# A change to a kernel

A Trainium2 kernel in Tile for eight cores. Each change is traced through the code before it is run; then its result is given, and at the end why.

## The inputs

From the reference program:

~~~python
D_MODEL = 1024
BATCH = 1
SEQ = 512
DEPTH = 1
CTX_LEN = 256
GRID_W = 64
CHUNK = 64
EPS = 1e-6
RET_HEADS = 4
RET_DK = 256
RET_DV = 512
RET_QK = RET_HEADS * RET_DK
RET_V = RET_HEADS * RET_DV
ROPE_THETA = 10000.0
ROPE_FREQS = RET_DK // 4
SSD_INNER = 2 * D_MODEL
SSD_HEADDIM = 64
SSD_HEADS = SSD_INNER // SSD_HEADDIM
SSD_GROUPS = 8
SSD_HPG = SSD_HEADS // SSD_GROUPS
SSD_STATE = 128
SSD_BC = SSD_GROUPS * SSD_STATE
SSD_CONV_W = 5
SSD_CONV_DIM = SSD_INNER + 2 * SSD_BC
SSD_NORM_GROUP = SSD_INNER // SSD_GROUPS
N_BRANCH = 2
IN_SIZES = (RET_QK, RET_QK, RET_V, RET_V, SSD_INNER, SSD_CONV_DIM, 2 * SSD_HEADS, N_BRANCH * D_MODEL)
IN_OFFSETS = tuple(int(o) for o in np.cumsum(IN_SIZES)[:-1])
IN_DIM = int(sum(IN_SIZES))
kernel_name = 'hybrid_retention_ssd_dit_layer'
_first_inputs = setup_float32
~~~

The reference program's inputs, by name, type and shape, before any split over the cores:

~~~text
x: bfloat16 [1, 512, 1024]
c: bfloat16 [1, 1024]
ctx: bfloat16 [1, 256, 1024]
c_ctx: bfloat16 [1024]
w_mod: bfloat16 [1, 1024, 3072]
b_mod: bfloat16 [1, 3072]
norm_pre_w: bfloat16 [1, 1024]
norm_post_w: bfloat16 [1, 1024]
w_in: bfloat16 [1, 1024, 14400]
ret_decay: bfloat16 [1, 2, 4]
ret_gn_w: bfloat16 [1, 2048]
ssd_conv_w: bfloat16 [1, 5, 4096]
ssd_conv_b: bfloat16 [1, 4096]
ssd_dt_bias: bfloat16 [1, 2, 32]
ssd_a_log: bfloat16 [1, 2, 32]
ssd_D: bfloat16 [1, 32]
ssd_norm_w: bfloat16 [1, 2048]
w_ret_o: bfloat16 [1, 2048, 1024]
w_ssd_o: bfloat16 [1, 2048, 1024]
w_out: bfloat16 [1, 1024, 1024]
~~~

## The kernel

This version passes the check below.

~~~python
import numpy as np
import ml_dtypes
import concourse.bass as bass
import concourse.tile as tile
from concourse import mybir
from concourse.libnrt import (
    PhysicalAddress,
    get_dma_mask_from_physical,
    logical_to_physical_core_id,
)
from concourse.kernels.custom_comms.mesh import (
    tile_mesh_allgather_device,
    tile_mesh_alltoall_device,
)
A8 = ("core_a", "core_b", "hbm")
GROUPS = [list(range(8))]
BF = mybir.dt.bfloat16
F32 = mybir.dt.float32
AF = mybir.ActivationFunctionType
ALU = mybir.AluOpType
EPS = 1e-6
def input_shard_spec():
    return {
        "w_mod": (None, None, A8),
        "b_mod": (None, A8),
        "ret_decay": (None, None, ("core_a", "core_b")),
        "ret_gn_w": (None, A8),
        "ssd_dt_bias": (None, None, A8),
        "ssd_a_log": (None, None, A8),
        "ssd_D": (None, A8),
        "ssd_norm_w": (None, A8),
    }
def rope_tables():
    t = np.arange(512)
    inv = 10000.0 ** (-np.arange(64, dtype=np.float64) / 64)
    ang = np.concatenate(
        [np.outer(inv, t // 64), np.outer(inv, t % 64)], axis=0
    )
    return np.concatenate([np.cos(ang), np.sin(ang)], axis=1).astype(ml_dtypes.bfloat16)
def kernel(tc, ins, outs):
    nc = tc.nc
    V, S, G, T, SP = nc.vector, nc.scalar, nc.gpsimd, nc.tensor, nc.sync
    out = outs[0]
    rope_dram = nc.inline_tensor(rope_tables(), name="rope_table")
    with tc.sbuf_pool(name="sb", bufs=1) as sb, tc.psum_pool(
        name="ps", bufs=1
    ) as pp:
        def sbt(shape, dt, name, bufs=1, tag=None):
            return sb.tile(shape, dt, name=name, tag=tag or name, bufs=bufs)
        def pst(name, dt=F32, cols=512):
            return pp.tile([128, cols], dt, name=name, tag="pj", bufs=5)
        def psx(name, dt=F32, cols=512):
            return pp.tile([128, cols], dt, name=name, tag="px", bufs=3)
        loads = {}
        def gate(load, *after):
            for a in after:
                tc.add_manual_dep(load.ins, a.ins.name, mybir.DependencyInfo(mybir.DependencyClass.Sync, mybir.DependencyReason.DATA), reason="load order")
            return load
        E = mybir.EngineType
        order = tc.manual_schedule(engines={E.PE, E.Activation, E.DVE, E.SP})
        order.__enter__()
        warm = sbt([128, 1], F32, "warm")
        V.memset(warm[:], 0.0)
        rowsa = sbt([16, 128], BF, "rowsa")
        rowsm = sbt([3, 128], BF, "rowsm")
        rowsb = sbt([8, 128], BF, "rowsb")
        rowsc = sbt([12, 128], BF, "rowsc")
        wmod = sbt([128, 8, 384], BF, "wmod", tag="w2")
        xl = sbt([128, 4, 1024], BF, "xl", tag="w0")
        xc = sbt([128, 2, 1024], BF, "xc", tag="zg")
        cwb = sbt([6, 4096], BF, "cwb", tag="w3")
        bcb = sbt([128, 22], BF, "bcb")
        wx = sbt([128, 8, 512], BF, "wx", tag="w1")
        wv = sbt([128, 8, 264], BF, "wv")
        wdt = sbt([128, 8, 64], BF, "wdt")
        xlv = ins["x"][0].rearrange("(a p) d -> p a d", p=128)
        xcv = ins["ctx"][0].rearrange("(a p) d -> p a d", p=128)
        win = ins["w_in"][0].rearrange("(k p) n -> p k n", p=128)
        wmv = ins["w_mod"][0].rearrange("(k p) n -> p k n", p=128)
        for k in range(4):
            SP.dma_start(out=wmod[:, 2 * k : 2 * k + 2], in_=wmv[:, 2 * k : 2 * k + 2])
        S.dma_start(out=rowsa[0:8, :], in_=ins["c"].rearrange("o (a p) -> (o a) p", p=128))
        S.activation(warm[:], warm[:], AF.Tanh)
        S.dma_start(out=rowsa[8:16, :], in_=ins["c_ctx"].rearrange("(a p) -> a p", p=128))
        S.dma_start(out=rowsm[:], in_=ins["b_mod"].rearrange("o (b p) -> (o b) p", p=128))
        S.dma_start(out=xl[:, 0, :], in_=xlv[:, 0, :])
        SP.dma_start(out=xl[:, 1, :], in_=xlv[:, 1, :])
        S.dma_start(out=xl[:, 2, :], in_=xlv[:, 2, :])
        SP.dma_start(out=xl[:, 3, :], in_=xlv[:, 3, :])
        pidt, pidv, pid = T.partition_id(), V.partition_id(), SP.partition_id()
        head = pid // 2
        par = pid % 2
        part = pidt % 2
        headv = pidv // 2
        onesf = sbt([128, 128], F32, "onesf")
        V.memset(onesf[:], 1.0)
        idf = sbt([128, 128], F32, "idf")
        def sel(o, op, sign):
            G.affine_select(out=o[:], in_=onesf[:], pattern=[[-sign, 128]], compare_op=op, fill=0.0, base=0, channel_multiplier=sign)
        sel(idf, ALU.is_equal, 1)
        onesb = sbt([128, 512], BF, "onesb", tag="kperm0")
        V.memset(onesb[:], 1.0)
        ident = sbt([128, 128], BF, "ident")
        V.tensor_copy(ident[:], idf[:])
        negh = sbt([128, 8], F32, "negh")
        V.memset(negh[:], -0.5)
        epsc = sbt([128, 2], F32, "epsc")
        V.memset(epsc[:, 0:1], EPS)
        V.memset(epsc[:, 1:2], 4 * EPS)
        G.dma_start(out=rowsb[:], in_=ins["norm_pre_w"].rearrange("o (a p) -> (o a) p", p=128))
        G.dma_start(out=cwb[0:5, :], in_=ins["ssd_conv_w"][0])
        G.dma_start(out=cwb[5:6, :], in_=ins["ssd_conv_b"][:, :])
        ssq = sbt([128, 2, 6], F32, "ssq")
        sqj = sbt([128, 1024], BF, "sqj", tag="ssrc")
        sqj2 = sbt([128, 1024], BF, "sqj2", tag="srcv")
        rst = sbt([128, 6], F32, "rst")
        diag = sbt([128, 6, 128], BF, "diag")
        hl = sbt([128, 8, 512], BF, "hl")
        hc = sbt([128, 8, 256], BF, "hc")
        scl = sbt([128, 8, 2], F32, "scl")
        def rows_sq(t):
            src = xl[:, t, :] if t < 4 else xc[:, t - 4, :]
            S.activation(sqj[:, 0:512], src[:, 0:512], AF.Square, accum_out=ssq[:, 0, t : t + 1])
            V.scalar_tensor_tensor(sqj2[:, 0:512], src[:, 512:1024], 1.0, src[:, 512:1024], ALU.mult, ALU.mult, accum_out=ssq[:, 1, t : t + 1])
            V.tensor_scalar(ssq[:, 1, t : t + 1], ssq[:, 1, t : t + 1], 1.0 / 1024, EPS, ALU.mult, ALU.add)
        def rows_sqrt(t):
            S.activation(rst[:, t : t + 1], ssq[:, 0, t : t + 1], AF.Sqrt, bias=ssq[:, 1, t : t + 1], scale=1.0 / 1024)
        def rows_diag(a, n=1):
            V.reciprocal(rst[:, a : a + n], rst[:, a : a + n])
            for t in range(a, a + n):
                V.tensor_scalar(diag[:, t, :], ident[:], rst[:, t : t + 1], None, ALU.mult)
        def htr(d, src, n, o):
            p = psx("phl", F32, 128 * n)
            for t in range(n):
                T.matmul(p[:, 128 * t : 128 * t + 128], src[:, t, 128 * d : 128 * d + 128], diag[:, o + t, :], start=True, stop=True)
            return p
        def hev(d, p, dst, c):
            if d % 2 == 0:
                V.tensor_scalar(dst[:, d, :], p[:], scl[:, d, c : c + 1], modv[:, d, c : c + 1], ALU.mult, ALU.add)
            else:
                S.activation(dst[:, d, :], p[:], AF.Identity, bias=modv[:, d, c : c + 1], scale=scl[:, d, c : c + 1])
        pr1 = psx("pr1", BF, 64)
        T.transpose(pr1[:, 0:16], rowsa[:], ident[0:16, 0:16])
        scb = sbt([128, 2, 8], BF, "scb")
        th = sbt([128, 16], F32, "th")
        S.activation(th[:], pr1[:, 0:16], AF.Tanh, scale=0.5)
        S.activation(warm[:], epsc[:, 0:1], AF.Sqrt)
        V.scalar_tensor_tensor(scb[:].rearrange("p a b -> p (a b)"), th[:], 1.0, pr1[:, 0:16], ALU.add, ALU.mult)
        pxl = [pst(f"pxl{ct}") for ct in range(2)]
        warmp = pxl[1]
        def warm_pe(n):
            for i in range(n):
                T.matmul(warmp[:], onesb[:, 0:128], onesb[:], start=True, stop=True)
        warm_pe(3)
        pm = psx("pm", F32, 8)
        for b in range(3):
            for k in range(8):
                T.matmul(pm[:, 2 * b : 2 * b + 2], wmod[:, k, 128 * b : 128 * b + 128], scb[:, :, k], start=(k == 0), stop=(k == 7))
        pr1b = psx("pr1b", BF, 64)
        T.transpose(pr1b[:, 0:3], rowsm[:], ident[0:3, 0:3])
        v1b = sbt([128, 11], F32, "v1b")
        V.tensor_copy(v1b[:, 0:3], pr1b[:, 0:3])
        mods = sbt([128, 3, 2], F32, "mods")
        modi = V.scalar_tensor_tensor(mods[:], pm[:, 0:6].rearrange("p (a b) -> p a b", b=2), 0.5, v1b[:, 0:3].unsqueeze(2).to_broadcast([128, 3, 2]), ALU.mult, ALU.add)
        moda = sbt([128, 8, 6], F32, "moda")
        tile_mesh_allgather_device(tc, moda[:], mods[:].rearrange("p a b -> p (a b)"), "R p f -> S p R f", replica_groups=GROUPS, stream="mod")
        modv = moda[:].rearrange("p r (b c) -> p (r b) c", c=2)
        lastsend = [modi]
        modtrig = tc.last_collective.last_trigger
        queue = []
        def load(o, i, depth=2):
            d = SP.dma_start(out=o, in_=i)
            if len(queue) < depth:
                gate(d, lastsend[0])
            else:
                gate(d, queue[-depth])
            queue.append(d)
        for k in range(4):
            gate(SP.dma_start(out=wx[:, 2 * k : 2 * k + 2, 0:256], in_=win[:, 2 * k : 2 * k + 2, bass.ds(pid * 256 + 8192, 256)]), modi)
        for t in range(2):
            SP.dma_start(out=xc[:, t, :], in_=xcv[:, t, :])
        load(wx[:, :, 256:384], win[:, :, bass.ds(pid * 128 + 10240, 128)], 4)
        load(wx[:, :, 384:512], win[:, :, bass.ds(pid * 128 + 11264, 128)], 4)
        SP.dma_start(out=bcb[:, 0:8], in_=ins["ssd_dt_bias"].rearrange("o a b -> (o a b)").partition_broadcast(128))
        SP.dma_start(out=bcb[:, 8:16], in_=ins["ssd_a_log"].rearrange("o a b -> (o a b)").partition_broadcast(128))
        load(wdt[:], win[:, :, 12288:12352], 4)
        load(wv[:, :, 0:256], win[:, :, bass.ds(pid * 256 + 2048, 256)], 4)
        SP.dma_start(out=bcb[:, 16:20], in_=ins["ssd_D"].rearrange("o a -> (o a)").partition_broadcast(128))
        SP.dma_start(out=bcb[:, 20:22], in_=ins["ret_decay"].rearrange("o a b -> (o a b)").partition_broadcast(128))
        wkq = sbt([128, 2, 8, 256], BF, "wkq", tag="w3")
        wk, wq = wkq[:, 0], wkq[:, 1]
        load(wk, win[:, :, bass.ds(head * 256 + 1024, 256)], 4)
        load(wq, win[:, :, bass.ds(head * 256, 256)], 4)
        rope = sbt([128, 2, 256], BF, "rope", tag="rsrc")
        load(rope[:], rope_dram[:, :].rearrange("p (a t) -> p a t", a=2)[:, :, bass.ds(par * 256, 256)], 4)
        wzg = sbt([128, 8, 512], BF, "wzg")
        load(wzg[:, :, 0:256], win[:, :, bass.ds(pid * 256 + 6144, 256)], 4)
        load(wzg[:, :, 256:512], win[:, :, bass.ds(pid * 256 + 4096, 256)], 4)
        SP.dma_start(out=rowsc[0:8, :], in_=ins["norm_post_w"].rearrange("o (a p) -> (o a) p", p=128))
        SP.dma_start(out=rowsc[8:10, :], in_=ins["ret_gn_w"].rearrange("o (a p) -> (o a) p", p=128))
        SP.dma_start(out=rowsc[10:12, :], in_=ins["ssd_norm_w"].rearrange("o (a p) -> (o a) p", p=128))
        wgt = sbt([128, 8, 256], BF, "wgt")
        load(wgt[:, :, 0:128], win[:, :, bass.ds(pid * 128 + 12352, 128)], 4)
        load(wgt[:, :, 128:256], win[:, :, bass.ds(pid * 128 + 13376, 128)], 4)
        wso = sbt([128, 16, 1024], BF, "wso")
        wsov = ins["w_ssd_o"][0].rearrange("(k p) n -> p k n", p=128)
        wrov = ins["w_ret_o"][0].rearrange("(k p) n -> p k n", p=128)
        wov = ins["w_out"][0].rearrange("(k p) n -> p k n", p=128)
        for i in range(8):
            load(wso[:, 2 * i : 2 * i + 2, :], wsov[:, 2 * i : 2 * i + 2, :])
        pr1d = psx("pr1d", BF, 64)
        T.transpose(pr1d[:, 0:8], rowsb[:], ident[0:8, 0:8])
        V.tensor_copy(v1b[:, 3:11], pr1d[:, 0:8])
        ph = {d: (psx if d < 3 else pst)("phl") for d in range(6)}
        def htile(t):
            for d in range(6):
                T.matmul(ph[d][:, 128 * t : 128 * t + 128], xl[:, t, 128 * d : 128 * d + 128], diag[:, t, :], start=True, stop=True)
        rows_sq(0)
        rows_sq(1)
        rows_sqrt(0)
        rows_diag(0)
        warm_pe(2)
        htile(0)
        rows_sq(2)
        rows_sqrt(1)
        rows_diag(1)
        htile(1)
        rows_sq(3)
        rows_sqrt(2)
        rows_sqrt(3)
        rows_diag(2)
        rows_diag(3)
        htile(2)
        htile(3)
        V.scalar_tensor_tensor(scl[:], modv[:, 8:16, :], 1.0, v1b[:, 3:11].unsqueeze(2).to_broadcast([128, 8, 2]), ALU.add, ALU.mult)
        for d in range(8):
            hev(d, ph[d], hl, 0)
            for ct in range(2):
                T.matmul(pxl[ct][:], wx[:, d, 128 * ct : 128 * ct + 128], hl[:, d, :], start=(d == 0), stop=(d == 7))
            if d < 2:
                ph[6 + d] = htr(6 + d, xl, 4, 0)
        mgt = sbt([128, 128], F32, "mgt")
        mlt = sbt([128, 128], F32, "mlt")
        mle = sbt([128, 128], F32, "mle")
        mge = sbt([128, 128], F32, "mge")
        half = sbt([128, 128], F32, "half")
        ui = sbt([128, 896], F32, "ui")
        with tc.issue_after(modtrig.ins):
            sel(mgt, ALU.is_gt, 1)
            sel(mge, ALU.is_ge, 1)
            sel(mlt, ALU.is_gt, -1)
            sel(mle, ALU.is_ge, -1)
            for a in range(4):
                G.tensor_copy(half[32 * a : 32 * a + 32, :].rearrange("p (b q) -> p b q", b=4), idf[32 * a : 32 * a + 32, 32 * a : 32 * a + 32].unsqueeze(1).to_broadcast([32, 4, 32]))
            G.iota(ui[:], pattern=[[1, 896]], base=-384, channel_multiplier=-1, allow_small_or_imprecise_dtypes=True)
        act = [sbt([128, 768 if ct < 3 else 512], BF, f"act{ct}") for ct in range(4)]
        raws, rawcs = {}, {}
        def xl_mm(ct):
            p = pst("pxl")
            for k in range(8):
                T.matmul(p[:], wx[:, k, 128 * ct : 128 * ct + 128], hl[:, k, :], start=(k == 0), stop=(k == 7))
            return p
        def xl_ev(ct, p):
            raw = sbt([128, 516], BF, f"raw{ct}", 4, tag="raw")
            G.memset(raw[:, 0:2], 0.0)
            G.memset(raw[:, 514:516], 0.0)
            (S.copy if ct % 2 else V.tensor_copy)(raw[:, 2:514], p[:])
            raws[ct] = raw
        def xc_mm(ct):
            p = pst("pxc", F32, 256)
            for k in range(8):
                T.matmul(p[:], wx[:, k, 128 * ct : 128 * ct + 128], hc[:, k, :], start=(k == 0), stop=(k == 7))
            rawc = sbt([128, 260], BF, f"rawc{ct}", 3, tag="rawc")
            G.memset(rawc[:, 0:2], 0.0)
            G.memset(rawc[:, 258:260], 0.0)
            V.tensor_copy(rawc[:, 2:258], p[:])
            rawcs[ct] = rawc
        def conv_dve(ct):
            acc = sbt([128, 512], F32, "cacc", tag="st")
            V.tensor_scalar(acc[:], raws[ct][:, 0:512], v2[:, ct, 0:1], None, ALU.mult)
            for k in range(1, 5):
                o = acc[:] if k < 4 else act[ct][:, 256:768]
                V.scalar_tensor_tensor(o, raws[ct][:, k : k + 512], v2[:, ct, k : k + 1], acc[:], ALU.mult, ALU.add)
        def conv_pool(ct):
            acc = sbt([128, 512], F32, "pacc", tag="tb")
            tmp = sbt([128, 512], F32, "ptmp", tag="tu")
            G.tensor_scalar(acc[:], raws[ct][:, 0:512], v2[:, ct, 0:1], None, ALU.mult)
            for k in range(1, 5):
                G.tensor_scalar(tmp[:], raws[ct][:, k : k + 512], v2[:, ct, k : k + 1], None, ALU.mult)
                G.tensor_tensor(acc[:] if k < 4 else act[ct][:, 256:768], acc[:], tmp[:], ALU.add)
        def conv_dve_silu(ct):
            S.activation(act[ct][:, 256:768], act[ct][:, 256:768], AF.Silu, bias=v2[:, ct, 5:6])
        def conv(ct):
            a, nt = act[ct], (768 if ct < 3 else 512)
            q = pst("pcv")
            for k in range(5):
                T.matmul(q[:], dgw[:, 5 * ct + k, :], raws[ct][:, k : k + 512], start=(k == 0), stop=(k == 4))
            S.activation(a[:, nt - 512 : nt], q[:], AF.Silu, bias=v2[:, ct, 5:6])
        def convc(ct):
            q = pst("pcvc", F32, 256)
            for k in range(5):
                T.matmul(q[:], dgw[:, 5 * ct + k, :], rawcs[ct][:, k : k + 256], start=(k == 0), stop=(k == 4))
            S.activation(act[ct][:, 0:256], q[:], AF.Silu, bias=v2[:, ct, 5:6])
        bcf = sbt([128, 22], F32, "bcf")
        vt = sbt([128, 6, 256], BF, "vt")
        dtr = sbt([128, 6, 8], F32, "dtr")
        def vproj(t):
            p = pst("pv", F32, 264)
            for k in range(8):
                lh = hc[:, k, 128 * t : 128 * t + 128] if t < 2 else hl[:, k, 128 * (t - 2) : 128 * (t - 2) + 128]
                T.matmul(p[:], lh, wv[:, k, :], start=(k == 0), stop=(k == 7))
            S.copy(vt[:, t, :], p[:, 0:256])
            S.copy(dtr[:, t, :], p[:, 256:264])
        perms = {}
        def perm(w, nm):
            res = []
            for b in range(2):
                o = sbt([128, 8, 128], BF, f"{nm}perm{b}", tag=f"{nm}perm{b}")
                V.tensor_copy(o[:].rearrange("p k (a f) -> p k a f", a=2), w.rearrange("p k (a b f) -> p k b a f", a=2, b=2)[:, :, b])
                res.append(o)
            perms[nm] = res
        rows_sq(4)
        rows_sq(5)
        rows_sqrt(4)
        rows_sqrt(5)
        rows_diag(4, 2)
        V.tensor_copy(wv[:, :, 256:260], wdt[:, :, bass.ds(pidv * 4, 4)])
        V.tensor_copy(wv[:, :, 260:264], wdt[:, :, bass.ds(pidv * 4 + 32, 4)])
        cwx = sbt([6, 512], BF, "cwx")
        V.tensor_copy(cwx[:, 0:256], cwb[:, bass.ds(pidv * 256, 256)])
        V.tensor_copy(cwx[:, 256:384], cwb[:, bass.ds(pidv * 128 + 2048, 128)])
        V.tensor_copy(cwx[:, 384:512], cwb[:, bass.ds(pidv * 128 + 3072, 128)])
        pr2 = psx("pr2", BF, 64)
        for ct in range(4):
            T.transpose(pr2[:, 6 * ct : 6 * ct + 6], cwx[:, 128 * ct : 128 * ct + 128], ident[0:6, 0:6])
        v2 = sbt([128, 4, 6], F32, "v2")
        V.tensor_copy(v2[:].rearrange("p a b -> p (a b)"), pr2[:, 0:24])
        dgw = sbt([128, 20, 128], BF, "dgw", tag="xw")
        for ct in range(4):
            G.tensor_tensor(dgw[:, 5 * ct : 5 * ct + 5, :], ident[:].unsqueeze(1).to_broadcast([128, 5, 128]), v2[:, ct, 0:5].unsqueeze(2).to_broadcast([128, 5, 128]), ALU.mult)
        p2 = xl_mm(2)
        ph = {}
        for d in range(3):
            ph[d] = htr(d, xc, 2, 4)
        p3 = pst("pxl")
        for d in range(8):
            hev(d, ph[d], hc, 1)
            T.matmul(p3[:], wx[:, d, 384:512], hl[:, d, :], start=(d == 0), stop=(d == 7))
            if d == 3:
                xl_ev(1, pxl[1])
            if d == 4:
                xl_ev(0, pxl[0])
            if d + 3 < 8:
                ph[d + 3] = htr(d + 3, xc, 2, 4)
        xl_ev(2, p2)
        V.tensor_copy(bcf[:], bcb[:])
        xl_ev(3, p3)
        perm(wk, "k")
        perm(wq, "q")
        mgtb = sbt([128, 128], BF, "mgtb")
        mltb = sbt([128, 128], BF, "mltb")
        mleb = sbt([128, 128], BF, "mleb")
        mgeb = sbt([128, 128], BF, "mgeb")
        for o, i in ((mgtb, mgt), (mltb, mlt), (mleb, mle), (mgeb, mge)):
            V.tensor_copy(o[:], i[:])
        dgD = sbt([128, 4, 128], BF, "dgD")
        for h in range(4):
            V.tensor_scalar(dgD[:, h, :], ident[:], bcf[:, 16 + h : 17 + h], None, ALU.mult)
        conv_dve(0)
        conv_pool(1)
        vproj(2)
        vproj(3)
        vproj(4)
        vproj(5)
        pr1c = psx("pr1c", BF, 64)
        T.transpose(pr1c[:, 0:12], rowsc[:], ident[0:12, 0:12])
        v1c = sbt([128, 12], F32, "v1c")
        V.tensor_copy(v1c[:], pr1c[:, 0:12])
        gw = sbt([128, 8], BF, "gw")
        V.tensor_tensor(gw[:], modv[:, 16:24, 0], v1c[:, 0:8], ALU.mult)
        vproj(0)
        vproj(1)
        mine = sbt([128, 1280], BF, "mine")
        kqx = sbt([128, 2, 1280], BF, "kqx")
        cos, sin = rope[:, 0, :], rope[:, 1, :]
        qkraw = {}
        def qk_mm(nm, b):
            p = pst("pqk", F32, 384)
            for k in range(8):
                T.matmul(p[:, 0:256], perms[nm][b][:, k, :], hl[:, k, bass.ds(part * 256, 256)], start=(k == 0), stop=(k == 7))
            if nm == "k":
                for k in range(8):
                    T.matmul(p[:, 256:384], perms[nm][b][:, k, :], hc[:, k, bass.ds(part * 128, 128)], start=(k == 0), stop=(k == 7))
                S.copy(mine[:, 384 * b : 384 * b + 128], p[:, 256:384])
            r = sbt([128, 256], BF, f"{nm}raw{b}")
            S.copy(r[:], p[:, 0:256])
            qkraw[nm, b] = r
        def qk_rope(nm):
            for b in range(2):
                o = 384 * b + 128 if nm == "k" else 768 + 256 * b
                t1 = sbt([128, 256], BF, "ropet", 2)
                t2 = sbt([128, 256], BF, "ropet", 2)
                V.tensor_tensor(t1[:], qkraw[nm, b][:], cos, ALU.mult)
                V.tensor_tensor(t2[:], qkraw[nm, 1 - b][:], sin, ALU.mult)
                V.tensor_tensor(mine[:, o : o + 256], t1[:], t2[:], ALU.subtract if b == 0 else ALU.add)
        V.tensor_tensor(dtr[:], dtr[:], bcf[:, 0:8].unsqueeze(1).to_broadcast([128, 6, 8]), ALU.add)
        dtf = dtr[:].rearrange("p a b -> p (a b)")
        dt = sbt([128, 6, 8], F32, "dt")
        S.activation(dt[:].rearrange("p a b -> p (a b)"), dtf, AF.Softplus)
        lg = sbt([128, 2], F32, "lg")
        S.activation(lg[:], bcf[:, 20:22], AF.Softplus, scale=-1.0)
        negA = sbt([128, 8], F32, "negA")
        S.activation(negA[:], bcf[:, 8:16], AF.Exp)
        av = sbt([128, 6, 8], F32, "av")
        V.scalar_tensor_tensor(av[:], dt[:], -1.0, negA[:].unsqueeze(1).to_broadcast([128, 6, 8]), ALU.mult, ALU.mult)
        avs = sbt([128, 2, 6, 8], BF, "avs")
        V.tensor_copy(avs[:, 0], av[:])
        V.tensor_tensor(avs[:, 1], av[:], avs[:, 0], ALU.subtract)
        qk_mm("k", 0)
        qk_mm("k", 1)
        nlb = sbt([128, 1], F32, "nlb")
        V.tensor_copy(nlb[:], lg[:, 1:2])
        lnq = -float(np.log(16.0))
        bfc = sbt([128, 3], F32, "bfc")
        V.tensor_scalar(lg[:], lg[:], -1.0, None, ALU.mult)
        V.memset(bfc[:, 2:3], lnq)
        V.tensor_scalar(bfc[:, 0:1], lg[:, 0:1], 256.0, lnq, ALU.mult, ALU.add)
        V.tensor_scalar(bfc[:, 1:2], lg[:, 1:2], 512.0, lnq, ALU.mult, ALU.add)
        tu = sbt([128, 896], F32, "tu")
        tb = sbt([128, 896], F32, "tb")
        V.tensor_scalar(tu[:], ui[:], 0.0, lg[:, 0:1], ALU.max, ALU.mult)
        V.tensor_scalar(tb[:], ui[:], 0.0, nlb[:, 0:1], ALU.min, ALU.mult)
        V.tensor_tensor(tu[:], tu[:], tb[:], ALU.add)
        qk_mm("q", 0)
        qk_rope("k")
        qk_mm("q", 1)
        pcs = psx("pcs", F32, 96)
        for b, (m, o) in enumerate(((mgtb, 0), (mltb, 4), (mleb, 0), (mgeb, 4))):
            for x in range(2):
                T.matmul(pcs[:, 24 * b : 24 * b + 24], m[:], avs[:, x, :, o : o + 4], start=(x == 0), stop=(x == 1))
        ee = sbt([128, 96], F32, "ee")
        S.activation(ee[:], pcs[:], AF.Exp)
        wfb = sbt([128, 6, 2, 4], F32, "wfb")
        eev = ee[:, 0:48].rearrange("p (d c h) -> p c d h", d=2, c=6)
        V.tensor_tensor(wfb[:], eev, dt[:].rearrange("p c (d h) -> p c d h", d=2), ALU.mult)
        eiv = ee[:, 48:96].rearrange("p (d c h) -> p c d h", d=2, c=6)
        etot = sbt([128, 6, 2, 4], F32, "etot")
        V.tensor_tensor(etot[:], eev, eiv, ALU.mult)
        ddt = sbt([128, 6, 4], F32, "ddt")
        V.tensor_tensor(ddt[:], dt[:, :, 0:4], dt[:, :, 4:8], ALU.subtract)
        dl = sbt([128, 896], BF, "dl")
        S.activation(dl[:], tu[:], AF.Exp, bias=bfc[:, 2:3])
        qk_rope("q")
        xc_mm(0)
        xc_mm(1)
        xc_mm(2)
        mms, mmt = {}, {}
        def mmul(c):
            cc = c + 2
            if c % 2 == 0:
                mmt[c // 2] = sbt([128, 2, 4, 128], BF, f"mm{c // 2}", tag=f"qperm{c // 2}")
            mm = mmt[c // 2][:, c % 2]
            for h in range(4):
                G.tensor_scalar(mm[:, h, :], mleb[:], ddt[:, cc, h : h + 1], dt[:, cc, 4 + h : 5 + h], ALU.mult, ALU.add)
            mms[c] = mm
        for c in range(4):
            mmul(c)
        with tc.collective(replica_groups=GROUPS, shared_outs=[kqx[:]], sems=1, stream="kq") as cc:
            (recv,) = cc.sems
            for arm in tc.SwitchCoreId([E.Pool]):
                rank = arm.logical % 8
                pair = [logical_to_physical_core_id(arm.logical - rank % 2 + r, arm.node_id_4, trn_type="TRN2") for r in range(2)]
                got = 0
                for r in (1 - rank % 2, rank % 2):
                    to = PhysicalAddress.from_phys(pair[r])
                    cc.remote_dma(kqx[:, rank % 2, :], mine[:], remote_sem=recv, pid=to.pnc, routing_id=to.rid, dma_engine_mask=get_dma_mask_from_physical(pair[rank % 2], pair[r]))
                    got += bin(get_dma_mask_from_physical(pair[r], pair[rank % 2])).count("1")
                cc.wait_inc(recv, got, acquire=[kqx[:]])
        conv_dve_silu(0)
        conv_dve_silu(1)
        conv(2)
        xs0, xs1, bT, cT = act
        xst = sbt([128, 6, 256], BF, "xst")
        bt = sbt([128, 6, 128], BF, "bt")
        xw = sbt([128, 6, 2, 256], BF, "xw")
        def tok(c, eng=S):
            p = psx("ptr", BF, 384)
            T.transpose(p[:, 0:128], xs0[:, 128 * c : 128 * c + 128], ident[:])
            T.transpose(p[:, 128:256], xs1[:, 128 * c : 128 * c + 128], ident[:])
            T.transpose(p[:, 256:384], bT[:, 128 * c : 128 * c + 128], ident[:])
            (S.copy if eng is S else V.tensor_copy)(xst[:, c, :], p[:, 0:256])
            V.tensor_copy(bt[:, c, :], p[:, 256:384])
        def weigh(c, eng):
            lo, hi = (0, 1) if c == 2 else ((1, 2) if c == 5 else (0, 2))
            eng.tensor_tensor(
                xw[:, c, lo:hi].rearrange("p d (h e) -> p d h e", h=4),
                xst[:, c, :].rearrange("p (h e) -> p h e", h=4).unsqueeze(1).to_broadcast([128, hi - lo, 4, 64]),
                wfb[:, c, lo:hi].unsqueeze(3).to_broadcast([128, hi - lo, 4, 64]),
                ALU.mult,
            )
        pin = [sbt([128, 2, 4, 128], BF, f"pin{i}", tag=f"kperm{i}") for i in range(2)]
        les = {}
        def seg(c):
            cc = c + 2
            rf = sbt([128, 4, 128], BF, "rf", 4)
            rb = sbt([128, 4, 128], BF, "rb", 4)
            G.tensor_tensor(rf[:], mleb[:].unsqueeze(1).to_broadcast([128, 4, 128]), av[:, cc, 0:4].unsqueeze(2).to_broadcast([128, 4, 128]), ALU.mult)
            G.tensor_tensor(rb[:], mgeb[:].unsqueeze(1).to_broadcast([128, 4, 128]), av[:, cc, 4:8].unsqueeze(2).to_broadcast([128, 4, 128]), ALU.mult)
            p = pst("pseg")
            T.matmul(p[:], mgtb[:], rf[:].rearrange("p h i -> p (h i)"), start=True, stop=False)
            T.matmul(p[:], mltb[:], rb[:].rearrange("p h i -> p (h i)"), start=False, stop=True)
            le = sbt([128, 4, 128], BF, "le", 4)
            S.activation(le[:].rearrange("p h i -> p (h i)"), p[:], AF.Exp)
            les[c] = le
        def segmul(c):
            mm = mms[c]
            G.tensor_tensor(mm, mm, ssc[:, c, :].unsqueeze(1).to_broadcast([128, 4, 128]), ALU.mult)
            G.tensor_tensor(pin[c // 2][:, c % 2], mm, les[c][:], ALU.mult)
        st = sbt([128, 4, 2, 256], BF, "st")
        s0 = sbt([128, 2, 256], BF, "s0")
        def contr(c, d):
            p = psx("pct", F32, 256)
            T.matmul(p[:], bt[:, c, :], xw[:, c, d, :], start=True, stop=True)
            return p
        def bch(c, d):
            return etot[:, c, d].unsqueeze(2).to_broadcast([128, 4, 64])
        def hv(ap):
            return ap.rearrange("p (h e) -> p h e", h=4)
        def state0(d):
            p = contr((0, 1)[d], d)
            V.tensor_copy(s0[:, d, :], p[:])
        def step(i, d):
            tgts = [2, 3, 4, 5] if d == 0 else [5, 4, 3, 2]
            c = ([1 - d] + tgts[:3])[i]
            prev = s0[:, d, :] if i == 0 else st[:, tgts[i - 1] - 2, d, :]
            p = contr(c, d)
            tm = sbt([128, 256], BF, "stm", 4)
            V.tensor_tensor(hv(tm[:]), hv(prev), bch(c, d), ALU.mult)
            V.tensor_tensor(st[:, tgts[i] - 2, d, :], tm[:], p[:], ALU.add)
        zg = sbt([128, 4, 512], BF, "zg")
        def zgproj(t):
            p = pst("pzg")
            for k in range(8):
                T.matmul(p[:], hl[:, k, 128 * t : 128 * t + 128], wzg[:, k, :], start=(k == 0), stop=(k == 7))
            S.activation(zg[:, t, :], p[:], AF.Silu)
        pr = sbt([128, 6, 512], BF, "pr")
        def score(j):
            p = pst("psc")
            for b in range(2):
                hf, o = (j, 384 * b) if j < 2 else ((j - 2) // 2, 384 * b + 128 + 128 * (j % 2))
                T.matmul(p[:], kqx[:, hf, o : o + 128], kqx[:, :, 768 + 256 * b : 1024 + 256 * b], start=(b == 0), stop=(b == 1))
            if j < 2:
                o = 128 - 128 * j
                dec = dc[:, o : o + 512]
            else:
                o = 384 - 128 * (j - 2)
                dec = dl[:, o : o + 512]
            V.tensor_tensor(pr[:, j, :], p[:], dec, ALU.mult)
        conv(3)
        convc(0)
        tok(2)
        convc(1)
        tok(5, V)
        convc(2)
        weigh(2, V)
        weigh(5, V)
        tok(3)
        tok(4, V)
        weigh(3, V)
        weigh(4, V)
        tok(0)
        tok(1, V)
        weigh(0, V)
        weigh(1, V)
        seg(0)
        seg(1)
        pS = psx("pS")
        for c in range(4):
            T.matmul(pS[:, 128 * c : 128 * c + 128], bT[:, 256 + 128 * c : 384 + 128 * c], cT[:, 128 * c : 128 * c + 128], start=True, stop=True)
        ssc = sbt([128, 4, 128], BF, "ssc")
        S.copy(ssc[:].rearrange("p c i -> p (c i)"), pS[:])
        score(2)
        state0(0)
        state0(1)
        score(3)
        step(0, 0)
        step(0, 1)
        score(4)
        score(5)
        df = sbt([128, 640], F32, "df", tag="tu")
        db = sbt([128, 640], F32, "db", tag="tb")
        S.activation(df[:], ui[:, 256:896], AF.Exp, bias=bfc[:, 0:1], scale=lg[:, 0:1])
        S.activation(db[:], ui[:, 256:896], AF.Exp, bias=bfc[:, 1:2], scale=nlb[:, 0:1])
        dc = sbt([128, 640], BF, "dc")
        V.tensor_tensor(dc[:], df[:], db[:], ALU.add)
        seg(2)
        seg(3)
        score(0)
        score(1)
        step(1, 0)
        step(1, 1)
        for c in range(2):
            segmul(c)
        zgproj(0)
        yr = sbt([128, 4, 256], BF, "yr", tag="tb")
        stt = sbt([128, 8], F32, "stt")
        sj = sbt([128, 256], BF, "sj", 2)
        def pv(i):
            p = pst("ppv", F32, 256)
            for j in range(6):
                T.matmul(p[:], pr[:, j, 128 * i : 128 * i + 128], vt[:, j, :], start=(j == 0), stop=(j == 5))
            S.activation(yr[:, i, :], p[:], AF.Identity, accum_out=stt[:, i : i + 1])
            S.activation(sj[:], p[:], AF.Square, accum_out=stt[:, 4 + i : 5 + i])
        for c in range(2, 4):
            segmul(c)
        pv(0)
        pv(1)
        step(2, 0)
        step(2, 1)
        pv(2)
        pv(3)
        sta = sbt([128, 8, 8], F32, "sta")
        tile_mesh_allgather_device(tc, sta[:], stt[:], "R p f -> S p R f", replica_groups=GROUPS, stream="stat")
        yz = sbt([128, 4, 256], BF, "yz", tag="tu")
        sq2 = sbt([128, 4], F32, "sq2")
        rs2 = sbt([128, 4], F32, "rs2")
        yis = {}
        def inter(c):
            p = psx("pin_")
            T.matmul(p[:], cT[:, 128 * c : 128 * c + 128], st[:, c].rearrange("p d f -> p (d f)"), start=True, stop=True)
            yi = sbt([128, 2, 256], BF, "yi", 2)
            V.tensor_tensor(
                yi[:].rearrange("p d (h e) -> p d h e", h=4),
                p[:].rearrange("p (d h e) -> p d h e", d=2, h=4),
                eiv[:, c + 2].unsqueeze(3).to_broadcast([128, 2, 4, 64]),
                ALU.mult,
            )
            yis[c] = yi
        def yout(c):
            py = psx("py", F32, 256)
            yi = yis[c]
            for h in range(4):
                hs = slice(64 * h, 64 * h + 64)
                T.matmul(py[:, hs], pin[c // 2][:, c % 2, h, :], xst[:, c + 2, hs], start=(h == 0), stop=False)
                T.matmul(py[:, hs], dgD[:, h, :], xst[:, c + 2, hs], start=False, stop=False)
            T.matmul(py[:], ident[:], yi[:, 0, :], start=False, stop=False)
            T.matmul(py[:], ident[:], yi[:, 1, :], start=False, stop=True)
            V.tensor_tensor(yz[:, c, :], py[:], zg[:, c, 0:256], ALU.mult)
            S.activation(sj[:], yz[:, c, :], AF.Square, accum_out=sq2[:, c : c + 1])
        zgproj(1)
        step(3, 0)
        step(3, 1)
        zgproj(2)
        inter(0)
        inter(1)
        zgproj(3)
        wro = [sbt([128, 4, 1024], BF, f"wro{i}", tag=f"w{i}") for i in range(4)]
        wo = [sbt([128, 2, 1024], BF, f"wo{i}", tag=t) for i, t in ((2, "hc"), (3, "wv"))]
        for i in range(2):
            load(wo[i][:], wov[:, 4 + 2 * i : 6 + 2 * i, :])
        wz = sbt([128, 4, 1024], BF, "wz", tag="wzg")
        for i in range(8):
            load(wro[i // 2][:, 2 * (i % 2) : 2 * (i % 2) + 2, :], wrov[:, 2 * i : 2 * i + 2, :])
        xres = sbt([128, 2, 256], BF, "xres")
        xrv = ins["x"][0][bass.ds(pid * 64, 64), :].rearrange("(h t) (g c) -> g t h c", h=2, g=4)
        for g in range(4):
            load(xres[32 * g : 32 * g + 32], xrv[g])
        for i in range(2):
            load(wz[:, 2 * i : 2 * i + 2, :], wov[:, 2 * i : 2 * i + 2, :])
        ssrc = sbt([128, 8, 2, 64], BF, "ssrc")
        srcv = sbt([128, 8, 128], BF, "srcv")
        rsrc = sbt([128, 8, 2, 64], BF, "rsrc")
        rrcv = sbt([128, 8, 128], BF, "rrcv", tag="qperm1")
        def transpose_out(y, dst, wcol):
            for kt in range(2):
                p = psx("pto", BF, 512)
                for c in range(4):
                    T.transpose(p[:, 128 * c : 128 * c + 128], y[:, c, 128 * kt : 128 * kt + 128], ident[:])
                pv_, w = p[:].rearrange("p (s t) -> p s t", t=64), v1c[:, 8 + wcol + kt : 9 + wcol + kt]
                if kt == 0:
                    V.tensor_scalar(dst[:, :, kt, :], pv_, w, None, ALU.mult)
                else:
                    S.activation(dst[:, :, kt, :], pv_, AF.Copy, scale=w)
        gsrc = sbt([128, 8, 2, 64], BF, "gsrc", tag="mine")
        grcv = sbt([128, 8, 128], BF, "grcv")
        pgt = {}
        def gateproj(b, lo=0, hi=8):
            if lo == 0:
                pgt[b] = pst("pgt")
            p = pgt[b]
            for k in range(lo, hi):
                T.matmul(p[:], wgt[:, k, 128 * b : 128 * b + 128], hl[:, k, :], start=(k == 0), stop=(k == 7))
            if hi == 8:
                S.activation(gsrc[:, :, b, :], p[:].rearrange("p (s t) -> p s t", t=64), AF.Tanh, scale=0.5)
        pst2 = sbt([128, 2, 8], F32, "pst2")
        V.tensor_copy(pst2[:], sta[:, bass.ds(headv * 2, 2), :])
        mom = sbt([128, 8], F32, "mom")
        V.tensor_tensor(mom[:], pst2[:, 0, :], pst2[:, 1, :], ALU.add)
        V.tensor_scalar(mom[:], mom[:], 1.0 / 512, None, ALU.mult)
        var = sbt([128, 4], F32, "var")
        V.tensor_tensor(var[:], mom[:, 0:4], mom[:, 0:4], ALU.mult)
        V.scalar_tensor_tensor(var[:], mom[:, 4:8], EPS, var[:], ALU.add, ALU.subtract)
        rs3 = sbt([128, 4], F32, "rs3")
        G.tensor_tensor(rs3[:], var[:], negh[:, 0:4], ALU.pow)
        nmr = sbt([128, 4], F32, "nmr")
        V.scalar_tensor_tensor(nmr[:], mom[:, 0:4], -1.0, rs3[:], ALU.mult, ALU.mult)
        for i in range(4):
            S.activation(yr[:, i, :], yr[:, i, :], AF.Identity, bias=nmr[:, i : i + 1], scale=rs3[:, i : i + 1])
            G.tensor_tensor(yr[:, i, :], yr[:, i, :], zg[:, i, 256:512], ALU.mult)
        yout(0)
        inter(2)
        yout(1)
        inter(3)
        yout(2)
        yout(3)
        gateproj(0, 0, 5)
        transpose_out(yr, rsrc, 0)
        tile_mesh_alltoall_device(tc, rrcv[:], rsrc[:].rearrange("p s b t -> p s (b t)"), replica_groups=GROUPS, stream="ret")
        V.tensor_scalar(sq2[:], sq2[:], 1.0 / 256, EPS, ALU.mult, ALU.add)
        G.tensor_tensor(rs2[:], sq2[:], negh[:, 0:4], ALU.pow)
        pgw = psx("pgw", F32, 256)
        for b in range(8):
            g = b // 2
            T.matmul(pgw[32 * g : 32 * g + 32, 128 * (b % 2) : 128 * (b % 2) + 128], gw[:, b : b + 1].to_broadcast([128, 32]), ident[:], start=True, stop=True, tile_position=(0, 32 * g))
        gwb = sbt([128, 256], F32, "gwb", tag="qperm0")
        S.copy(gwb[:], pgw[:])
        gateproj(0, 5, 8)
        for c in range(4):
            V.tensor_scalar(yz[:, c, :], yz[:, c, :], rs2[:, c : c + 1], None, ALU.mult)
        gateproj(1)
        tile_mesh_alltoall_device(tc, grcv[:], gsrc[:].rearrange("p s b t -> p s (b t)"), replica_groups=GROUPS, stream="gate")
        transpose_out(yz, ssrc, 2)
        tile_mesh_alltoall_device(tc, srcv[:], ssrc[:].rearrange("p s b t -> p s (b t)"), replica_groups=GROUPS, stream="ssd")
        rank0 = nc.partition_id()
        gv = grcv[:].rearrange("p r (b t) -> p r b t", b=2)
        def oproj(w, rcv, b, nm, lo, hi, o, p):
            for ct in range(lo, hi):
                for k in range(16):
                    T.matmul(p[:, 64 * ct : 64 * ct + 64], w[k // 4][:, k % 4, 128 * ct : 128 * ct + 128], rcv[:, k // 2, 64 * (k % 2) : 64 * (k % 2) + 64], start=(k == 0), stop=(k == 15))
            V.scalar_tensor_tensor(o[:, lo:hi, :], gv[:, lo:hi, b, :], 1.0, p[:, 64 * lo : 64 * hi].rearrange("p (c t) -> p c t", t=64), ALU.add, ALU.mult)
        os_ = sbt([128, 8, 64], BF, "os_", 4, tag="le")
        or_ = sbt([128, 8, 64], BF, "or_", 4, tag="le")
        mg = sbt([128, 8, 64], BF, "mg", 4, tag="le")
        oproj(wro, rrcv, 0, "por", 0, 8, or_, pst("por"))
        S.activation(warm[:], epsc[:, 0:1], AF.Sqrt)
        pos = [pst("pos0"), pst("pos1")]
        wsos = [wso[:, 4 * i : 4 * i + 4, :] for i in range(4)]
        po = [pst("po0", F32, 256), pst("po1", F32, 256)]
        def wout(th, lo, hi):
            for ct in range(lo, hi):
                for g in range(4):
                    T.matmul(po[th][32 * g : 32 * g + 32, :], mg[:, ct, 32 * th : 32 * th + 32], (wz[:, ct] if ct < 4 else wo[ct // 2 - 2][:, ct % 2])[:, 256 * g : 256 * g + 256], start=(ct == 0), stop=(ct == 7), tile_position=(0, 32 * g))
        oproj(wsos, srcv, 1, "pos", 0, 6, os_, pos[0])
        V.tensor_tensor(mg[:, 0:6, :], os_[:, 0:6, :], or_[:, 0:6, :], ALU.add)
        oproj(wsos, srcv, 1, "pos", 6, 8, os_, pos[1])
        V.tensor_tensor(mg[:, 6:8, :], os_[:, 6:8, :], or_[:, 6:8, :], ALU.add)
        so = sbt([128, 2], F32, "so")
        rs4 = sbt([128, 2], F32, "rs4")
        oj = sbt([128, 2, 256], BF, "oj", tag="kraw0")
        of = sbt([128, 2, 256], F32, "of", tag="wgt")
        ob = sbt([128, 2, 256], BF, "ob", 4, tag="le")
        oa = sbt([128, 2, 8, 256], BF, "oa", tag="wso")
        pss = [psx(f"pss{th}", F32, 2) for th in range(2)]
        def onorm(th):
            S.activation(oj[:, th], po[th][:], AF.Square, accum_out=so[:, th : th + 1])
            V.tensor_tensor(of[:, th], po[th][:], gwb[:], ALU.mult)
            if th == 0:
                wout(1, 0, 8)
            T.matmul(pss[th][:, 0:1], half[:], so[:, th : th + 1], start=True, stop=True)
            S.activation(rs4[:, th : th + 1], pss[th][:, 0:1], AF.Sqrt, bias=epsc[:, 1:2], scale=1.0 / 1024)
            V.reciprocal(rs4[:, th : th + 1], rs4[:, th : th + 1])
            V.scalar_tensor_tensor(ob[:, th], of[:, th], rs4[:, th : th + 1], xres[:, th], ALU.mult, ALU.add)
        wout(0, 0, 8)
        onorm(0)
        onorm(1)
        order.__exit__(None, None, None)
        for th in range(2):
            with tc.collective(replica_groups=GROUPS, shared_outs=[oa[:, th]], sems=1, stream=f"out{th}") as cc:
                (recv,) = cc.sems
                for arm in tc.SwitchCoreId([E.Pool]):
                    rank = arm.logical % 8
                    first = logical_to_physical_core_id(arm.logical - rank, arm.node_id_4, trn_type="TRN2")
                    node = [logical_to_physical_core_id(arm.logical - rank + r, arm.node_id_4, trn_type="TRN2") for r in range(8)]
                    masks = [get_dma_mask_from_physical(p, first) for p in node]
                    to = PhysicalAddress.from_phys(first)
                    cc.remote_dma(oa[:, th, rank, :], ob[:, th], remote_sem=recv, pid=to.pnc, routing_id=to.rid, dma_engine_mask=masks[rank])
                    if rank == 0:
                        cc.wait_inc(recv, sum(bin(m).count("1") for m in masks), acquire=[oa[:, th]])
        ov = out[0].rearrange("(r h t) (g c) -> h g t r c", t=32, h=2, g=4)
        with tc.If(rank0 == 0):
            for th in range(2):
                for g in range(4):
                    (SP if g % 2 == 0 else S).dma_start(out=ov[th, g], in_=oa[32 * g : 32 * g + 32, th])
~~~

## The check

Each version is built for the chip and then run in the instruction-level simulator with its race detector on. The run must end, and the outputs must be finite and agree with the reference within bounds. A version can fail by a data race, a semaphore race, a deadlock, NaN or inf, wrong values, a read of memory that it has not written, or a refusal by the build. The simulator fills memory that was never written with NaN and refuses most reads of bytes that still belong to an earlier tile. Tile gives a tile its slot at its first write; tiles of one tag take their slots in the order in which the code first writes them, while other ready work may be reordered; a deadlock over slots is found when the kernel is built.

## Change 1, to the kernel above

~~~diff
--- before.py
+++ after.py
@@ -125,10 +125,11 @@
             V.tensor_scalar(ssq[:, 1, t : t + 1], ssq[:, 1, t : t + 1], 1.0 / 1024, EPS, ALU.mult, ALU.add)
         def rows_sqrt(t):
             S.activation(rst[:, t : t + 1], ssq[:, 0, t : t + 1], AF.Sqrt, bias=ssq[:, 1, t : t + 1], scale=1.0 / 1024)
-        def rows_diag(a, n=1):
-            V.reciprocal(rst[:, a : a + n], rst[:, a : a + n])
-            for t in range(a, a + n):
-                V.tensor_scalar(diag[:, t, :], ident[:], rst[:, t : t + 1], None, ALU.mult)
+        def rows_diag(t, eng):
+            if eng is V:
+                V.tensor_scalar(diag[:, t, :], ident[:], rst[:, t : t + 1], None, ALU.divide)
+            else:
+                G.tensor_tensor(diag[:, t, :], ident[:], rst[:, t : t + 1].to_broadcast([128, 128]), ALU.divide)
         def htr(d, src, n, o):
             p = psx("phl", F32, 128 * n)
             for t in range(n):
@@ -151,7 +152,7 @@
         def warm_pe(n):
             for i in range(n):
                 T.matmul(warmp[:], onesb[:, 0:128], onesb[:], start=True, stop=True)
-        warm_pe(3)
+        rows_sq(0)
         pm = psx("pm", F32, 8)
         for b in range(3):
             for k in range(8):
@@ -215,21 +216,22 @@
         def htile(t):
             for d in range(6):
                 T.matmul(ph[d][:, 128 * t : 128 * t + 128], xl[:, t, 128 * d : 128 * d + 128], diag[:, t, :], start=True, stop=True)
-        rows_sq(0)
         rows_sq(1)
         rows_sqrt(0)
-        rows_diag(0)
-        warm_pe(2)
+        rows_diag(0, G)
+        warm_pe(5)
         htile(0)
         rows_sq(2)
         rows_sqrt(1)
-        rows_diag(1)
+        rows_diag(1, G)
+        warm_pe(1)
         htile(1)
         rows_sq(3)
         rows_sqrt(2)
+        rows_diag(2, G)
         rows_sqrt(3)
-        rows_diag(2)
-        rows_diag(3)
+        rows_diag(3, V)
+        warm_pe(1)
         htile(2)
         htile(3)
         V.scalar_tensor_tensor(scl[:], modv[:, 8:16, :], 1.0, v1b[:, 3:11].unsqueeze(2).to_broadcast([128, 8, 2]), ALU.add, ALU.mult)
@@ -237,6 +239,11 @@
             hev(d, ph[d], hl, 0)
             for ct in range(2):
                 T.matmul(pxl[ct][:], wx[:, d, 128 * ct : 128 * ct + 128], hl[:, d, :], start=(d == 0), stop=(d == 7))
+            if d == 5:
+                cwx = sbt([6, 512], BF, "cwx")
+                V.tensor_copy(cwx[:, 0:256], cwb[:, bass.ds(pidv * 256, 256)])
+                V.tensor_copy(cwx[:, 256:384], cwb[:, bass.ds(pidv * 128 + 2048, 128)])
+                V.tensor_copy(cwx[:, 384:512], cwb[:, bass.ds(pidv * 128 + 3072, 128)])
             if d < 2:
                 ph[6 + d] = htr(6 + d, xl, 4, 0)
         mgt = sbt([128, 128], F32, "mgt")
@@ -323,13 +330,10 @@
         rows_sq(5)
         rows_sqrt(4)
         rows_sqrt(5)
-        rows_diag(4, 2)
+        rows_diag(4, V)
+        rows_diag(5, V)
         V.tensor_copy(wv[:, :, 256:260], wdt[:, :, bass.ds(pidv * 4, 4)])
         V.tensor_copy(wv[:, :, 260:264], wdt[:, :, bass.ds(pidv * 4 + 32, 4)])
-        cwx = sbt([6, 512], BF, "cwx")
-        V.tensor_copy(cwx[:, 0:256], cwb[:, bass.ds(pidv * 256, 256)])
-        V.tensor_copy(cwx[:, 256:384], cwb[:, bass.ds(pidv * 128 + 2048, 128)])
-        V.tensor_copy(cwx[:, 384:512], cwb[:, bass.ds(pidv * 128 + 3072, 128)])
         pr2 = psx("pr2", BF, 64)
         for ct in range(4):
             T.transpose(pr2[:, 6 * ct : 6 * ct + 6], cwx[:, 128 * ct : 128 * ct + 128], ident[0:6, 0:6])
~~~

### Trace

1. The hunks, in order.
   - `rows_diag(a, n)` becomes `rows_diag(t, eng)`. The in-place `V.reciprocal` on `rst` goes, and `diag[:, t, :]` is `ident` divided by `rst[:, t]`, on Vector or on GpSimd.
   - `warm_pe(3)` before `pm` is replaced by `rows_sq(0)`, which touches `sqj`, `sqj2`, `ssq` and `xl[:, 0]`.
   - The row sequence loses its `rows_sq(0)`. Diagonals 0, 1, 2 go to G and 3 to V, and the warm matmuls become 5, 1, 1 (bank of `pxl[1]`, tag "pj").
   - The `cwx` tile and its three copies move into the d loop at `d == 5`. They read `cwb` (tag "w3").
   - `rows_diag(4, 2)` becomes two V calls, and the old `cwx` block goes.

2. Does dropping the reciprocal leave a reader with the wrong quantity? `rows_sqrt` writes `rst[:, t]` = sqrt(sum/1024 + EPS), since `ssq[:, 1, t]` already holds its half of the sum over 1024 plus EPS and enters as bias. The old code stored 1/rst and multiplied. The new code computes ident / rst, giving 1/rst on the diagonal and 0/rst = 0 elsewhere. The EPS term keeps rst positive, so there is no 0/0. A search for `rst` finds only `rows_sqrt` and `rows_diag`. Values for t = 0, 3 and 5 are the same up to rounding, and the output stays bf16.

3. Are the operands legal? On Vector, `ident[:]` is bf16 [128, 128], the scalar is an fp32 [128, 1] pointer, and one op is given, the same shape as the old multiply. The operand order is tensor divided by scalar. On GpSimd both inputs and the output are SBUF; `rst[:, t:t+1].to_broadcast([128, 128])` is a step-0 read along the free dimension. The `dgw` line has the same dtypes: bf16 `ident` broadcast, fp32 `v2` broadcast, bf16 out. The Trainium skill on the Vector engine names a hardware divide among its ALU operations. For divide on GpSimd the Trainium skill does not say; the kernel's own `G.tensor_tensor(..., ALU.pow)` shows that this instruction takes more than add and multiply. No printed line refuses it.

4. Who orders the GpSimd diagonal? Writers before it are V (`ident`, from `idf`, which G selects) and Activation (`rst`). The reader is PE, in `htile(t)` and in `htr` for `ph[6]` and `ph[7]`. All are pool tiles, so Tile draws the edges V to G, ACT to G and G to PE with semaphores. Pool is outside `manual_schedule`, so its place on the queue is the scheduler's choice, but the edges hold. GpSimd core k reads partitions 16k to 16k+15 of both inputs and writes the same ones, and the consumer is on PE, so no cross-core stale read arises.

5. Can the Pool queue form a cycle with the "mod" all-gather? The collective needs `mods`, hence `pm`, `wmod`, `scb`, `v1b[:, 0:3]`. On PE the `pm` matmuls and `pr1b` precede `htile(0)`. On V, `modi` comes after the V half of `rows_sq(0)` and before everything of `rows_sq(1)`.
   - Case diag 0 ahead of the send on Pool: it waits for `rst[:, 0]`, from ACT after Square 0 and Square 1. These need `xl[:, 0]`, `xl[:, 1]` and the V tail of `rows_sq(0)`, none of which needs moda. The send then proceeds.
   - Case diag 0 after a Pool wait for peers: each peer's `mods` is independent of any diag, so the wait ends.
   Neither order closes a cycle, on one core or among eight.

6. Does `rows_sq(0)` block anything by being early? On ACT it follows the `Sqrt` warm-up; on V it follows `scb`. It waits for the `xl[:, 0]` DMA, issued on the scalar queue before those instructions. `ssq` is allocated earlier and only columns 0 are written. `sqj` and `sqj2` (tags "ssrc", "srcv") get their first write here; the later tiles of those tags, `ssrc` and `srcv`, come far below. The next V items, `v1b` and `modi`, follow without dependence on PE diagonals. The consequence is at most a delay.

7. PSUM slots with the warm matmuls moved. Tag "pj" has 5 slots. First writes are now: `pxl[1]` at `warm_pe(5)`, `ph[3]`, `ph[4]`, `ph[5]` at `htile(0)`, `pxl[0]` at d = 0, ct = 0. That is five live tiles in five slots. Tag "px" has 3: `pr1`, `pm`, `pr1b`, then `pr1d` into the slot of `pr1`, freed by Tanh and the `scb` op. Then `ph[0..2]` follow after the reads by `modi` and by the `v1b` copies, all before `rows_sq(1)` on V. `ph[6]` at d = 0 takes the slot of `ph[0]` after `hev(0)`. The order of each tag is as the three slots need.

8. Do the interleaved warm matmuls disturb a sum? Warm matmuls write all 512 columns of the `pxl[1]` bank with start and stop both True; `htile` writes other banks. Within a `ph` bank each tile t writes columns 128t to 128t+127 once with start=True; the Trainium skill on PSUM says such a start clears bits and leaves data, and nothing there accumulates. Then `pxl[1]` begins at d = 0 with start=True, which overwrites the warm result. `onesb` (tag "kperm0") has its last read in the third warm call, before `perm(wk, "k")` on V writes that slot. PE reaches that read once diag 1 and earlier work is done, so no cycle arises.

9. The `cwx` move. Is `cwx` written before it is read, and under that name? The `if d == 5` body runs once in `range(8)`, binding a local of `kernel`. The three copies cover columns 0:256, 256:384 and 384:512, and `pr2` reads 128*ct for ct = 0..3, all covered. `cwb` rows 0:5 and 5:6 come from the two G DMAs, which Tile orders ahead of the copies.

10. Does tag "w3" lock up? The SP load of `wk` must wait until `cwb` is released by the copies on V. V at that point needs `hev` 0, 2 and 4, hence `ph`, `scl`, `modv`. The hev loop's matmuls read `wx[..., 0:256]`, loaded on SP before `wk`. `ph[6]` and `ph[7]` need `xl`, diags and a tag "px" slot that an earlier `hev` frees. Everything V waits for is ahead of `wk` on SP or on other queues, and the copies now sit earlier in V's order than before, so the set of prerequisites shrinks.

11. Context tiles: `rows_diag(4, V)` and `rows_diag(5, V)` follow both `rows_sqrt` calls, and `htr(d, xc, 2, 4)` reads `diag[:, 4]` and `diag[:, 5]`. Both are written, so the context path has its bytes.

12. Weighing. No race, slot cycle, unwritten read or value change was found. The riskiest new access is the GpSimd divide into `diag[:, t, :]`, read by `htile(t)`; Tile's tracked edge on `diag` closes its order, and the `dgw` line matches its operand form. What remains is builder acceptance of divide there, on which no printed line tells against it. The forecast is a pass.

Verdict before the run: it passes the check (chance of passing: 86 in 100).

### Result

The version was refused by the build.

~~~text
AssertionError: tensor_tensor on nc.gpsimd: divide with in0 dt.bfloat16, in1 dt.float32 and out dt.bfloat16 has no Pool-engine datapath: with a floating-point out the Pool engine runs only pow, or add, subtract and mult on floating-point inputs (neuron-cc: NCC_IBIR766 "the Pool engine only supports pow/add/subtract/mult for float TensorTensor", or NCC_IXCG966 / NCC_IXCG083 when in0 is a 32- or 64-bit integer); use nc.vector.tensor_tensor
~~~

## Trying a fix

The message refuses a Pool `tensor_tensor` whose op is divide, with in0 bf16, in1 fp32 and out bf16. Those are `ident`, `rst` and `diag` in the G branch of `rows_diag`, which the change added and calls for t = 0, 1 and 2. For a float output Pool's `tensor_tensor` has pow, add, subtract and mult only, so the `ALU.pow` line from which step 3 argued says nothing for divide. No other G line divides; the other divide is on V. The repair can supply 1/rst on Pool: raise `rst` to -1 in fp32, then multiply `ident` by it, in the operand form of `dgw`. The exponent can sit in `negh[:, 4:8]`, since both readers of `negh` take columns 0:4. Moving the three diagonals to V would also build, but would undo their placement.

~~~diff
--- before.py
+++ after.py
@@ -104,5 +104,6 @@
         V.tensor_copy(ident[:], idf[:])
         negh = sbt([128, 8], F32, "negh")
-        V.memset(negh[:], -0.5)
+        V.memset(negh[:, 0:4], -0.5)
+        V.memset(negh[:, 4:8], -1.0)
         epsc = sbt([128, 2], F32, "epsc")
         V.memset(epsc[:, 0:1], EPS)
@@ -130,5 +131,6 @@
                 V.tensor_scalar(diag[:, t, :], ident[:], rst[:, t : t + 1], None, ALU.divide)
             else:
-                G.tensor_tensor(diag[:, t, :], ident[:], rst[:, t : t + 1].to_broadcast([128, 128]), ALU.divide)
+                G.tensor_tensor(rst[:, t : t + 1], rst[:, t : t + 1], negh[:, 4:5], ALU.pow)
+                G.tensor_tensor(diag[:, t, :], ident[:], rst[:, t : t + 1].to_broadcast([128, 128]), ALU.mult)
         def htr(d, src, n, o):
             p = psx("phl", F32, 128 * n)
~~~

Both Pool operations are in the message's list and repeat printed operand forms. `rst` is positive, so its power -1 is finite; each of columns 0 to 2 is inverted once and read by its own diagonal only. No tile or slot is added, and the in-place write keeps each core on its own partitions. The remaining risk is a fault that the refusal hid: the Vector divide in `tensor_scalar`, or the moved `cwx` and warm matmuls. A pass is likely. Chance of passing: 85 in 100.

The patched version stopped with an error in the simulator.

~~~text
concourse.bass_interp.WorkerFailure: Worker process crashed during simulation: 2 (exit code 1), 3 (exit code 1), 4 (exit code 1), 5 (exit code 1), 6 (exit code 1), 7 (exit code 1), 8 (exit code 1)
Worker 2 raised NotImplementedError: DVE TensorScalarPtr wait:S[Activation_88]>=11 out=[dt.bfloat16@diag_155_set+384:[[768, 128], [1, 128]]] in=[dt.bfloat16@ident_140_set:[[128, 128], [1, 128]], dt.float32@rst_154_set+3:[[6, 128], [1, 1]]] op0=AluOpType.divide reverse0=False op1=AluOpType.bypass reverse1=False apply_transpose=False is_tensor_scalar_addr=False is_scalar_tensor_tensor=False is_tensor_tensor_scan=False negate_second_output=False  update:S[DVE_88]++1 layer=timed_kernel: divide has no VectorE implementation on trn2 (neuron-cc rejects it); use GpSimd
(The other workers' errors are in this exception's `raised`, and on stderr.)
~~~

### A second try, on top of the first

The first cause held: the build now accepts the Pool branch, and a second fault that the refusal hid shows. Its trust in the Vector divide was wrong. Worker 2 names a DVE `TensorScalarPtr` with op0 divide, `diag` at offset 384, `ident`, and `rst` at offset 3. Since 384 = 3 * 128, this is `rows_diag(3, V)`, and trn2 has no VectorE divide. The V branch that the change wrote sends t = 4 and t = 5 through the same op, so one line serves all three. The hint to use GpSimd would meet the first refusal. The branch must supply 1/rst on V: `V.reciprocal` on that column, then the multiply, both forms of the original kernel. Each column's `rows_sqrt` precedes its call. A search finds no other divide.

~~~diff
--- before.py
+++ after.py
@@ -129,5 +129,6 @@
         def rows_diag(t, eng):
             if eng is V:
-                V.tensor_scalar(diag[:, t, :], ident[:], rst[:, t : t + 1], None, ALU.divide)
+                V.reciprocal(rst[:, t : t + 1], rst[:, t : t + 1])
+                V.tensor_scalar(diag[:, t, :], ident[:], rst[:, t : t + 1], None, ALU.mult)
             else:
                 G.tensor_tensor(rst[:, t : t + 1], rst[:, t : t + 1], negh[:, 4:5], ALU.pow)
~~~

With this patch no divide is left on either engine. Columns 3, 4 and 5 are each inverted once on V and columns 0 to 2 once on Pool, so none is inverted twice. The two V operations stood in the passing kernel, and no tile is added. What remains is a later fault in code the simulator had not reached, such as the moved `cwx` copies or the Pool order; the recount of slots and waits shows none. Chance of passing: 91 in 100.

The patched version passed the check.

The run confirms that no refused divide is left and that the values agree; it was a simulator run, not one on a chip. The patch cures the fault and gives up only the single-operation division. The second try's "would meet the first refusal" is unproven: that refusal names `tensor_tensor`, so a GpSimd `tensor_scalar` divide was not judged. Moving the diagonals "would also build", but the second run's fault shows they would then stop in the simulator.

## Why change 1 failed

What decides the first refusal is a builder rule about the operation with a floating-point out: matching the dtypes of the `dgw` line does not help. Before the change nothing met it, because each `G.tensor_tensor` on floating-point data used mult, add or pow, and `diag` was made by a Vector multiply after `V.reciprocal`.

The second rule, which the second run's message gives, is that divide has no VectorE implementation on trn2. The same old pair of operations kept the Vector lines clear of it.

On a chip. The build refuses this version, so no program exists and nothing reaches a chip.

The trace in hindsight. Step 3 went wrong for both engines. For Pool it set `ALU.divide` beside the `dgw` line, which uses `ALU.mult`, and argued that the `pow` call "shows that this instruction takes more than add and multiply". One extra operation does not show that another exists. The printed code held a hint: the change alone brought divide to Pool.

For Vector it took the hardware divide that the Trainium skill describes under `Reciprocal` as leave for `ALU.divide` in `tensor_scalar`. A divide inside the reciprocal does not make a divide that a kernel may issue. The old pair of `V.reciprocal` and a multiply was the only form with printed support.

Step 12 named the Pool instruction as the riskiest access, yet called it a pass because no printed line spoke against it, and it left the Vector divide out. Both rules had to be known as tool rules.

To carry over. When a change gives an engine a new ALU operation, check that operation for that instruction on that engine: a floating-point `tensor_tensor` on GpSimd has pow, add, subtract and mult, and VectorE on trn2 has no divide. Matching dtypes on another operation, or a divide inside the reciprocal, settles neither.
